# A change to a kernel

A Trainium2 kernel in Tile. Each change is traced through the code before it is run; then its result is given, and at the end why.

## The inputs

From the reference program:

~~~python
D_MODEL = 1024
BATCH = 1
SEQ = 1024
DEPTH = 2
DEC_BATCH = 8
DEC_SEQ = 1
PAST_LEN = 8192
PAGE_SIZE = 128
N_A_LAYERS = (DEPTH + 1) // 2
N_C_LAYERS = DEPTH // 2
A_HEADS = 4
A_DK = 128
A_DV = 128
A_KW = A_HEADS * A_DK
A_WIDTH = A_HEADS * A_DV
A_CHUNK = 32
B_WIDTH = D_MODEL - A_WIDTH
SC_WIDTH = 3
EVEN_SPLITS = (A_KW, 2 * A_KW, 2 * A_KW + A_WIDTH, 2 * A_KW + 2 * A_WIDTH,
               2 * A_KW + 2 * A_WIDTH + B_WIDTH, 2 * A_KW + 2 * A_WIDTH + 2 * B_WIDTH)
IN_EVEN = 2 * A_KW + 2 * A_WIDTH + 3 * B_WIDTH
M_INNER = 2 * D_MODEL
M_HEADDIM = 64
M_HEADS = M_INNER // M_HEADDIM
M_STATE = 128
M_GROUPS = 4
M_HPG = M_HEADS // M_GROUPS
M_CONV = 4
M_CHUNK = 64
M_GN = M_GROUPS * M_STATE
M_CONV_DIM = M_INNER + 2 * M_GN
IN_ODD = M_INNER + M_CONV_DIM + M_HEADS
D_FF = 4 * D_MODEL
EPS = 1e-6
kernel_name = 'hybrid_hgrn2_shortconv_ssd_step'
~~~

The reference program's inputs, by name, type and shape:

~~~text
x_prompt: float32 [1, 1024, 1024]
x_sample: float32 [8, 1, 1024]
c_prompt: float32 [1, 1024]
c_sample: float32 [8, 1024]
state_hgrn: float32 [1, 8, 4, 128, 128]
state_shortconv: float32 [1, 8, 2, 512]
state_ssm: float32 [1, 8, 32, 64, 128]
state_mconv: float32 [1, 8, 3, 3072]
ada_w: float32 [2, 1024, 6144]
ada_b: float32 [2, 6144]
norm_mix: float32 [2, 1024]
norm_mlp: float32 [2, 1024]
norm_final: float32 [1024]
w_in_even: float32 [1, 1024, 3584]
hgrn_lb: float32 [2, 512]
hgrn_gnorm: float32 [1, 128]
sc_w: float32 [1, 3, 512]
w_out_even: float32 [1, 1024, 1024]
w_in_odd: float32 [1, 1024, 5152]
mconv_w: float32 [1, 4, 3072]
mconv_b: float32 [1, 3072]
dt_bias: float32 [1, 32]
a_log: float32 [1, 32]
d_skip: float32 [1, 32]
m_norm: float32 [1, 2048]
w_out_odd: float32 [1, 2048, 1024]
mlp_w1: float32 [2, 1024, 4096]
mlp_w2: float32 [2, 4096, 1024]
~~~

## The kernel

This version passes the check below. Parts that the changes do not touch are left out, as marked.

~~~python
from contextlib import ExitStack
import concourse.bass as bass
import concourse.tile as tile
from concourse import mybir
from concourse._compat import with_exitstack
F32 = mybir.dt.float32
F32R = mybir.dt.float32r
BF16 = mybir.dt.bfloat16
I32 = mybir.dt.int32
AF = mybir.ActivationFunctionType
ALU = mybir.AluOpType
P = 128
D = 1024
KT = 8
T = 1024
NS = 8
TT = T + NS
EPS = 1e-6
NFF = 32
BLK = ((0, 256, 256), (256, 264, 256), (520, 512, 512), (0, 520, 512))
HALF = (0, 0, 1, 0)
HALF_BLKS = ((0, 1), (2,))
HALF_N = (520, 512)
OFF = (0, 256, 0, 0)
GRP = ((0,), (1,), (2,), (0, 1))
W2 = 524
N2, N3E, N3O, N3M = 8, 14, 6, 8
AHEAD = 3
RATE_A, RATE_B, RATE_E = 0.9, 0.7, 1.0
FLUSH = 1
_V = {}
# ... lines 32 to 36 left out
NV = _n
CM = {"ident": (0, 128), "cmask": (128, 128), "dmask": (256, 128), "sel": (384, 16)}
NCM = 400
def unit_order():
    o = []
    head = lambda h: 2 * [("e", h), ("e", 4 + h), ("e", 8 + h), ("e", 12 + h)]
    o += head(0) + head(1) + head(2) + [("eo", 0), ("eo", 1)] + head(3)
    o += [("e", 20), ("e", 24), ("e", 21), ("e", 25), ("eo", 2), ("eo", 3), ("e", 16), ("e", 17)]
    o += [("e", 22), ("e", 26), ("e", 23), ("e", 27), ("eo", 4), ("eo", 5), ("e", 18), ("e", 19), ("eo", 6), ("eo", 7)]
    for l in range(2):
        if l == 1:
            o += odd_order()
        for c in range(NFF // 4):
            o += [(f"w1{l}", 4 * c + j) for j in range(4)] + [(f"w2{l}", 4 * c + j) for j in range(4)]
    return o
def odd_order():
    bcx = lambda i: [("o", 32 + i % 4), ("o", 36 + i % 4)] + [("o", 16 + 4 * (i % 4) + m) for m in range(4)]
    z = lambda i: [("o", 4 * (i % 4) + m) for m in range(4)]
    out = lambda i: [("oo", 4 * (i % 4) + m) for m in range(4)]
    o = [("dt", 0)] + bcx(0)
    for i in range(8):
        if i == 3:
            o += z(3) + out(2) + [("dt", 0)] + bcx(4)
        else:
            o += (bcx(i + 1) if i < 7 else []) + z(i) + (out(i - 1) if i else [])
    return o + out(7)
HX = TT // 2
NPAIR = NFF // 2
LEAD, TAIL = 8, 2
PROD = (1, 6, 7, 5, 2, 4, 3)
ENDS = range(LEAD), range(NPAIR - TAIL, NPAIR)
SPLIT = {p for r in ENDS for p in r}
FRONT = [[(p, q) for p in r for q in (1, 2)] for r in ENDS]
BACK = lambda r, qs=PROD: [(p, q) for p in r for q in qs if p not in SPLIT or q not in (1, 2)]
AREST = (BACK(range(2, NPAIR - TAIL - 2)) + FRONT[1] + BACK(range(NPAIR - TAIL - 2, NPAIR - 1))
         + BACK((NPAIR - 1,), (6, 7, 4, 5, 3)))
AOPS = FRONT[0] + BACK((0, 1), (6, 7)) + BACK((0, 1), (5, 4, 3)) + AREST
APREP = (FRONT[0] + BACK((0,), (6, 7, 4, 3)) + BACK((1,), (6, 7)) + BACK((0, 1), (5,)) + BACK((1,), (4, 3)) + AREST)
APOS = {o: i for i, o in enumerate(APREP)}
def pair_tiles(p):
    return 8 * (p // 4) + p % 4, 8 * (p // 4) + p % 4 + 4
def work_order():
    o = []
    units = unit_order()
    for l in range(2):
        first = units.index((f"w1{l}", 0))
        o += units[:first] if l == 0 else odd_order()
        o += [(f"a{l}", j) for j in range(len(APREP) // 2)]
        for c in range(NFF // 4):
            o += [(f"w2{l}", 4 * c + j) for j in ((2, 3, 0, 1) if c == 0 else range(4))]
    return o
class Background:
    def __init__(self):
        self.gens = []
        self.width, self.rate, self.due = 2, 1.0, 0.0
    def add(self, g, first=False):
        self.gens.insert(0 if first else len(self.gens), g)
        return g
    def step(self, g):
        if next(g, self) is self:
            self.gens.remove(g)
    def tick(self, n=1):
        self.due += n * self.rate
        while self.due >= 1.0:
            self.due -= 1.0
            for g in self.gens[:self.width]:
                self.step(g)
    def drain(self, *which):
        for g in which:
            while g in self.gens:
                self.step(g if self.width == 1 else self.gens[0])
@with_exitstack
def kernel_body(ctx: ExitStack, tc: tile.TileContext, A: dict):
    nc = tc.nc
    V, S, PE = nc.vector, nc.scalar, nc.tensor
    cst = ctx.enter_context(tc.tile_pool(name="cst", bufs=1))
    big = ctx.enter_context(tc.tile_pool(name="big", bufs=1))
    wp = ctx.enter_context(tc.tile_pool(name="wp", bufs=1))
    tp = ctx.enter_context(tc.tile_pool(name="tp", bufs=1))
    dr = ctx.enter_context(tc.tile_pool(name="dr", bufs=1, space=bass.MemoryType.DRAM))
# ... lines 117 to 121 left out
    def phase(ectx, name, n3=0, extra_w=0, nff=2):
        ph.pool = ectx.enter_context(tc.tile_pool(name=name, bufs=1))
        ph.n3, ph.extra_w, ph.nw, ph.nff = n3, extra_w, 0, nff
    def psum(ectx, name, npg=4, npsm=4, npd=0):
        ph.ps = ectx.enter_context(tc.tile_pool(name="ps" + name, bufs=1, space=bass.MemoryType.PSUM))
        ph.npg, ph.npsm, ph.npd = npg, npsm, npd
    def t2(w=W2, dt=F32):
        t = tp.tile([P, W2], dt, name="t2", tag="t2", bufs=N2)
        return t[:, :w]
    def t3(w=W2, dt=F32):
        t = ph.pool.tile([P, W2], dt, name="t3", tag="t3", bufs=ph.n3)
        return t[:, :w]
    def sm(w):
        t = tp.tile([P, 64], F32, name="sm", tag="sm", bufs=6)
        return t[:, :w]
    def pd():
        return ph.ps.tile([P, 2, 512], F32, name="pd", tag="pd", bufs=ph.npd)
    def pg():
        if not ph.npg:
            return pd()[:, 0]
        return ph.ps.tile([P, 512], F32, name="pg", tag="pg", bufs=ph.npg)
    def psm():
        if not ph.npsm:
            return pd()[:, 0]
        return ph.ps.tile([P, 512], F32, name="psm", tag="psm", bufs=ph.npsm)
    def dma(out, in_):
        nc.sync.dma_start(out=out, in_=in_)
    def dma_aux(out, in_):
        tc.keep_in_program_order(nc.gpsimd.dma_start(out=out, in_=in_))
    bg = Background()
    cv = cst.tile([P, NV], F32, name="cv")
    cm = cst.tile([P, NCM], F32, name="cm")
    ct = cst.tile([P, KT, 32], F32, name="ct")
    dma(ct, A["cT"])
    dma(cv, A["cvec"])
    dma(cm, A["cmat"])
    def vec(name, i=0, w=1):
        o = _V[name][0]
        return cv[:, o + i:o + i + w]
# ... lines 161 to 164 left out
    ones = cst.tile([P, P], F32, name="ones")
    V.memset(ones, 1.0)
    scanm = cst.tile([P, 512], BF16, name="scanm")
    V.memset(scanm, 1.0)
    V.memset(scanm.rearrange("p (a t) -> p a t", t=64)[:, :, 0:1], 0.0)
    epst = cst.tile([P, 1], F32, name="epst")
    V.memset(epst, EPS)
    def new_x(dt=F32):
        return big.tile([P, KT, TT], dt, name="x", tag="x")
    x = new_x()
    table = [None]
    def act(out, in_, func, **kw):
        if func in (AF.Exp, AF.Ln):
            if table[0] != "le":
                tc.keep_in_program_order(S.preload_act_table_set("natural_log_exp_and_others"))
                table[0] = "le"
        elif func in (AF.Sigmoid, AF.Silu):
            table[0] = func
        S.activation(out, in_, func, **kw)
    mod = cst.tile([P, 96, 9], F32, name="mod")
    act(ct, ct, AF.Silu)
    def ada_gen(l, alloc, groups, depth=1):
        todo = []
        for g, ch in enumerate(groups):
            if len(ch) == 4:
                todo += [(g, [(c, k) for c in ch]) for k in range(KT)]
            else:
                todo += [(g, [(c, k + r) for c in ch for r in range(2)]) for k in range(0, KT, 2)]
        raws = []
        def load():
            if todo:
                g, parts = todo.pop(0)
                rs = [alloc(512) for _ in range(4)]
                for raw, (c, k) in zip(rs, parts):
                    dma(raw, A["ada"][12 * l + c][:, k * 512:k * 512 + 512])
                raws.append((g, rs, [k for _, k in parts]))
        for _ in range(depth):
            load()
        yield
        for g, ch in enumerate(groups):
            n = KT if len(ch) == 4 else KT // 2
            pt = psm()
            for i in range(n):
                gg, rs, ks = raws.pop(0)
                assert gg == g
                for j in (3, 0, 1, 2):
                    mm = PE.matmul(pt[32 * j:32 * j + 32], ct[:, ks[j]], rs[j], start=i == 0, stop=i == n - 1,
                                   tile_position=(0, 32 * j))
                    if j < 3 or pinned[0]:
                        tc.keep_in_program_order(mm)
                load()
                yield
            st = alloc(512)
            S.copy(st, pt)
            pm = psm()
            for q in range(4):
                mm = PE.transpose(pm[:, q * P:q * P + P], st[:, q * P:q * P + P], ident)
                if pinned[0]:
                    tc.keep_in_program_order(mm)
            d = 4 * (ch[1] - ch[0])
            i0 = 48 * l + 4 * ch[0]
            w = len(ch)
            to = lambda a: a.rearrange("p (j q) b -> p j q b", q=4)[:, ::d // 4]
            bias = vec("adab", i0, d * (w - 1) + 4).rearrange("p (j q) -> p j q", q=4)[:, ::d // 4].unsqueeze(3) \
                .broadcast_to([P, w, 4, 9])
            out = to(mod[:, i0:i0 + d * (w - 1) + 4, :])
            if w == 4:
                V.tensor_add(out, pm.rearrange("p (q j b) -> p j q b", q=4, j=4)[:, :, :, 0:9], bias)
            else:
                pv = pm.rearrange("p (q j r b) -> p r j q b", q=4, j=2, r=2)
                tmp = alloc(72).rearrange("p (j q b) -> p j q b", j=2, q=4)
                V.tensor_add(tmp, pv[:, 0, :, :, 0:9], bias)
                V.tensor_add(out, pv[:, 1, :, :, 0:9], tmp)
            yield
    ada, ada_rate = [iter(())], [1]
    pinned = [False]
    def ada_steps(n):
        for _ in range(n):
            next(ada[0], None)
    def mi(l, comp):
        return l * 48 + comp * 8
    def make_amod(l, comp, nname, a=None, ks=slice(0, KT)):
        if a is None:
            a = cst.tile([P, KT, 9], F32, name="am", tag="am", bufs=2)
        i, n = mi(l, comp) + ks.start, ks.stop - ks.start
        V.tensor_scalar(a[:, ks], mod[:, i:i + n, :], -0.5, -0.5, op0=ALU.mult, op1=ALU.add)
        V.tensor_mul(a[:, ks], a[:, ks], vec(nname, l * 8 + ks.start, n).unsqueeze(2).broadcast_to([P, n, 9]))
        return a
    order = work_order()
    WIDX = {}
    for u in unit_order():
        if u not in WIDX:
            WIDX[u] = len(WIDX)
    wpos = [0]
    units = []
    limit = [0]
    def load_unit(kind, idx):
        raw = wp.tile([P, 1024], F32, name="raw", tag="raw", bufs=2)
        dma(raw, A["W"][WIDX[(kind, idx)]])
        return raw
    asrc = {}
    def operand(l, p, q):
        key = (l, p)
        m1, m2 = pair_tiles(p)
        if key not in asrc:
            r = asrc[key] = {}
            w = load_unit(f"w1{l}", m1)
# ... lines 272 to 275 left out
            r[4] = a22
            r[5], r[6] = t3(512), t3(512)
            V.tensor_add(r[5], a21, a22)
            V.tensor_add(r[6], r[5], a11)
            r["a"] = a11, a12, a21, r[6]
        r = asrc[key]
        if q in (7, 3):
            a11, a12, a21, s2 = r["a"]
            r[q] = t3(512)
            V.tensor_add(r[q], *((a11, a21) if q == 7 else (a12, s2)))
        return r.pop(q)
    def prep(kind, idx, raw=None):
        pool, sfx, n = wp, "", 3
# ... lines 289 to 292 left out
        if (kind[:2], idx) == ("w2", NFF - 1):
            t = big.tile([P, 4160], F32R, name="wx", tag="hB", bufs=2)
            hi, lo = t[:, 0:1024], t[:, 1024:2048]
            raw = load_unit(kind, idx)
            S.copy(hi, raw)
            V.tensor_sub(lo, raw, hi.bitcast(F32))
            return hi, lo
        hi = pool.tile([P, 1024], F32R, name="whi", tag="whi" + sfx, bufs=n)
        lo = pool.tile([P, 1024], F32R, name="wlo", tag="wlo" + sfx, bufs=n)
        if kind[0] == "a":
            l, ops = int(kind[1]), APREP[2 * idx:2 * idx + 2]
            if ops in ([(p, 1), (p, 2)] for p in SPLIT):
                raw = load_unit(f"w1{l}", pair_tiles(ops[0][0])[0])
                S.copy(hi, raw)
                V.tensor_sub(lo, raw, hi.bitcast(F32))
                return hi, lo
            for i in range(2):
                src = operand(l, *ops[i])
                c = slice(512 * i, 512 * i + 512)
                S.copy(hi[:, c], src)
                V.tensor_sub(lo[:, c], src, hi[:, c].bitcast(F32))
            return hi, lo
        if raw is None:
            raw = load_unit(kind, idx)
        S.copy(hi, raw)
        V.tensor_sub(lo, raw, hi.bitcast(F32))
        return hi, lo
    def need(kind, idx):
        i = wpos[0]
        assert order[i] == (kind, idx), (i, order[i], kind, idx)
        wpos[0] += 1
        ada_steps(ada_rate[0])
        while len(units) <= min(i + AHEAD, max(i, limit[0] - 1)):
            units.append(prep(*order[len(units)]))
        u, units[i] = units[i], None
        return u
    def mm3(pt, trip, first=True, last=True):
        n = len(trip)
        for i, (wh, wl, xh, xl) in enumerate(trip):
            mm = PE.matmul(pt, wh, xh, start=first and i == 0, stop=False)
            if pinned[0]:
                tc.keep_in_program_order(mm)
            PE.matmul(pt, wh, xl, start=False, stop=False)
            PE.matmul(pt, wl, xh, start=False, stop=last and i == n - 1)
    def new_h(hf, tag=None):
        n = HALF_N[hf]
        tag = tag or ("hA", "hB")[hf]
        hh = big.tile([P, KT, n], F32R, name="hh", tag=tag, bufs=2, padded_shape=[P, KT, 520])
        hl = big.tile([P, KT, n], F32R, name="hl", tag=tag, bufs=2, padded_shape=[P, KT, 520])
        return hh, hl
    H = [None, None]
    hgen = {}
    def hsl(k, b):
        n, hf, o = BLK[b][1], HALF[b], OFF[b]
        return H[hf][0][:, k, o:o + n], H[hf][1][:, k, o:o + n]
    def h_trip(unit, b, ks=range(KT)):
        hi, lo = unit
        return [(hi[:, k * P:k * P + P], lo[:, k * P:k * P + P]) + hsl(k, b) for k in ks]
    def gemm_h(unit, b):
        pt = pg()[:, :BLK[b][1]]
        mm3(pt, h_trip(unit, b))
        return pt
    def rms(sq, n):
        out = []
        for o, w in ((0, n),) if n <= 512 else ((0, 256), (256, n - 256)):
            pt = psm()
            PE.matmul(pt[:, :w], ones, sq[:, o:o + w], start=True, stop=True)
            out.append((o, w, pt))
        return out
    def newton(pts, n, cnt, l=None):
        l = t2(n) if l is None else l
        v = t2(n)
        for o, w, pt in pts:
            act(l[:, o:o + w], pt[:, :w], AF.Ln, bias=epst, scale=1.0 / cnt)
            S.activation(v[:, o:o + w], pt[:, :w], AF.Identity, bias=epst, scale=1.0 / cnt)
        act(l, l, AF.Exp, scale=-0.5)
        q = t2(n)
        S.activation(q, l, AF.Square)
        V.tensor_mul(q, q, v)
        V.scalar_tensor_tensor(l, q, 3.0, l, op0=ALU.subtract, op1=ALU.mult)
        return l
    class Norm:
        def __init__(self, b):
            self.b, self.acc, self.prev = b, None, None
        def add(self, m):
            s, n, _ = BLK[self.b]
            if self.acc is None:
                self.acc = t2(n)
                S.activation(self.acc, x[:, m, s:s + n], AF.Square)
            else:
                q = t2(n)
                S.activation(q, x[:, m, s:s + n], AF.Square)
                V.tensor_add(self.acc, self.acc, q)
        def rstd(self, r=None):
            s, n, _ = BLK[self.b]
            return newton(rms(self.acc, n), n, D, r)
        def finish(self, am, shi):
            for _ in self.finish_gen(am, shi):
                pass
        def finish_gen(self, am, shi, r=None, k0=0, k1=KT):
            s, n, npr = BLK[self.b]
            if r is None:
                r = self.rstd()
            o = OFF[self.b]
            hh, hl = H[HALF[self.b]]
            def samples():
                nk = k1 - k0
                q = sm(nk * NS).rearrange("p (k b) -> p k b", b=NS)
                V.tensor_mul(q, x[:, k0:k1, 512:520], r[:, npr:n].unsqueeze(1).broadcast_to([P, nk, NS]))
                V.tensor_mul(q, q, am[:, k0:k1, 1:9])
                V.tensor_add(q, q, mod[:, shi + k0:shi + k1, 1:9])
                hs = hh[:, k0:k1, o + npr:o + n]
                S.copy(hs, q)
                V.tensor_sub(hl[:, k0:k1, o + npr:o + n], q, hs.bitcast(F32))
            for k in range(k0, k1):
                if k0 + 1 == k1 - 3 == k and npr < n:
                    samples()
                q = t2(npr)
                V.scalar_tensor_tensor(q, x[:, k, s:s + npr], am[:, k, 0:1], r[:, :npr], op0=ALU.mult, op1=ALU.mult)
                hs = hh[:, k, o:o + npr]
                S.activation(hs, q, AF.Identity, bias=mod[:, shi + k, 0:1])
                V.scalar_tensor_tensor(hl[:, k, o:o + npr], q, mod[:, shi + k, 0:1], hs.bitcast(F32),
                                       op0=ALU.add, op1=ALU.subtract)
                if k % 2:
                    yield
            if k1 - k0 == KT and npr < n:
                samples()
    class Resid:
        def __init__(self, gi):
            self.gi = gi
            self.acc = tp.tile([P, KT, NS], F32, name="racc", tag="racc", bufs=2)
            V.memset(self.acc, 0.0)
        def add(self, m, b, pt):
            s, n, npr = BLK[b]
            V.scalar_tensor_tensor(x[:, m, s:s + npr], pt[:, :npr], mod[:, self.gi + m, 0:1], x[:, m, s:s + npr],
                                   op0=ALU.mult, op1=ALU.add)
            if npr < n:
                V.tensor_add(self.acc[:, m, :], pt[:, npr:n], self.acc[:, m, :])
        def fin_sample(self, m):
            V.tensor_mul(self.acc[:, m, :], self.acc[:, m, :], mod[:, self.gi + m, 1:9])
            V.tensor_add(x[:, m, 512:520], x[:, m, 512:520], self.acc[:, m, :])
    def out_tile(ws, srcs, res, m, b):
        n = BLK[b][1]
        pt = pg()
        mm3(pt[:, :n], [w + s(b) for w, s in zip(ws, srcs)])
        res.add(m, b, pt[:, :n])
    def out_seq(ws, srcs, res):
        seq = [(m, b) for m in range(KT) for b in range(3)]
        seq[:6] = [(0, 0), (0, 1), (1, 0), (1, 1), (0, 2), (1, 2)]
        for i, (m, b) in enumerate(seq):
            out_tile(ws(m), srcs, res, m, b)
            if i % 2:
                bg.tick()
    def late(nm, gen):
        for m in range(KT):
            nm.add(m)
            if m % 2:
                yield
        for _ in range(4):
            yield
        yield from gen
    def out_last(ws, srcs, res, grps, last, lazy=()):
        for g in grps:
            nm = Norm(g) if last(g) else None
            for m in range(KT):
                for b in GRP[g]:
                    out_tile(ws(m), srcs, res, m, b)
                if 1 in GRP[g]:
                    res.fin_sample(m)
                if nm and g not in lazy:
                    nm.add(m)
                if g != 0 or m == 1:
                    bg.tick()
            if nm:
                gen = last(g)(nm)
                hgen[g] = bg.add(late(nm, gen) if g in lazy else gen)
    def rows(units):
        return lambda m: [(hi[:, m * P:m * P + P], lo[:, m * P:m * P + P]) for hi, lo in units]
    def quads(units):
        return lambda m: [(units[m // 2][0][:, c:c + P], units[m // 2][1][:, c:c + P])
                          for c in range(m % 2 * P, 1024, 256)]
    FW = 1040
    def new_ff():
        return (ph.pool.tile([P, FW], F32R, name="ffh", tag="ffh", bufs=ph.nff),
                ph.pool.tile([P, FW], F32R, name="ffl", tag="ffl", bufs=ph.nff))
    def ff_src(ff):
        return lambda b: (ff[0][:, BLK[b][0]:BLK[b][0] + BLK[b][1]], ff[1][:, BLK[b][0]:BLK[b][0] + BLK[b][1]])
    def split_to(hi, lo, src):
        S.copy(hi, src)
        V.tensor_sub(lo, src, hi.bitcast(F32))
    M = {}
    xd = dr.tile([P, KT, TT], F32, name="xd")
    def spill(b):
        s, n, _ = BLK[b]
        for k in range(0, KT, 2):
            dma_aux(xd[:, k:k + 2, s:s + n], x[:, k:k + 2, s:s + n])
    def mlp_norm(nm, am, shi, r=None):
        b = nm.b
        s, n, npr = BLK[b]
        if b == 3:
            M["B1"] = [big.tile([P, KT, HX], F32R, name="hh", tag="hA", bufs=2, padded_shape=[P, KT, 520])
                       for _ in range(2)]
        if r is None:
            r = nm.rstd()
            yield
        if npr < n:
            q = x[:, :, 512:520]
            V.tensor_mul(q, q, r[:, npr:n].unsqueeze(1).broadcast_to([P, KT, NS]))
            V.tensor_mul(q, q, am[:, :, 1:9])
            V.tensor_add(q, q, mod[:, shi:shi + 8, 1:9])
        for k in range(KT):
            q = x[:, k, s:s + npr]
            V.scalar_tensor_tensor(q, q, am[:, k, 0:1], r[:, :npr], op0=ALU.mult, op1=ALU.mult)
            S.activation(q, q, AF.Identity, bias=mod[:, shi + k, 0:1])
            if b == 3:
                split_to(M["B1"][0][:, k], M["B1"][1][:, k], x[:, k, 0:HX])
            if k % 2:
                yield
    def mlp_sums():
        hs = lambda k, i: x[:, k, i * HX:i * HX + HX]
        Q = [big.tile([P, KT, HX], F32R, name="hh", tag="hB", bufs=2, padded_shape=[P, KT, 520]) for _ in range(2)]
        R = [ph.pool.tile([P, KT, HX], F32R, name="hr", tag="hr", bufs=2, padded_shape=[P, KT, 520]) for _ in range(2)]
# ... lines 515 to 533 left out
    def mlp_more_sums():
        hs = lambda k, i: x[:, k, i * HX:i * HX + HX]
        h2 = lambda k, i: x[:, k:k + 2, i * HX:i * HX + HX]
        o2 = lambda t, k: (t[0][:, k:k + 2], t[1][:, k:k + 2])
        Q, R = M["Q"], M["R"]
# ... lines 539 to 544 left out
        for k in range(4):
            V.tensor_sub(ts[k], hs(k, 0), hs(4 + k, 0))
        yield
        X = M["X"] = new_x(F32R)
# ... lines 549 to 553 left out
    def mlp(l, res, last, lorder=(3, 2), more=None):
        nonlocal x
        bg.width = 1
        fd = [dr.tile([P, 2, TT], F32R, name="fd", tag=f"fd{i}") for i in range(NFF)]
# ... lines 558 to 560 left out
        def ff_out(m, half, src, sign):
# ... lines 562 to 564 left out
            if stage[0] is None:
                hi, lo = t2(HX, F32R), t2(HX, F32R)
                split_to(hi, lo, r)
                for i, a in enumerate((hi, lo)):
                    dma_aux(fd[m][:, i, half * HX:half * HX + HX], a)
            else:
# ... lines 571 to 575 left out
        def product(w, q, pt):
            o, (hi, lo) = w
            for hb in range(2):
                c = slice(hb * HX // 2, (hb + 1) * HX // 2)
                mm3(pt[:, hb, 0:HX // 2], [(hi[:, o + k * P:o + k * P + P], lo[:, o + k * P:o + k * P + P],
                                            M[q][k][0][:, c], M[q][k][1][:, c]) for k in range(4)])
        def load_ff(c):
            pool, tag = ((big, "hA"), (ph.pool, "hr"), (big, "hB"), (ph.pool, "hr"), (big, "hB"), (ph.pool, "hr"),
                         (big, "hA"), (ph.pool, "hr"))[c]
            ffs = [pool.tile([P, 4, FW], F32R, name="ffc", tag=tag, bufs=2) for _ in range(2)]
            yield ffs
            for j in range(4):
                for i in range(2):
                    dma_aux(ffs[i][:, j, 0:TT], fd[4 * c + j][:, i])
                    yield
        def kept(p):
            if p in SPLIT and p not in saved:
                saved[p] = t3(HX)
                dma_aux(saved[p], keep[p])
        got, ffs = [], None
        for i, (p, q) in enumerate(AOPS):
# ... lines 597 to 624 left out
            if q == 1:
                U[p, 1] = t2(HX)
                S.copy(v2(U[p, 1]), pv)
                if p in SPLIT:
                    keep[p] = dr.tile([P, HX], F32, name="kept", tag=f"kept{p}")
# ... lines 630 to 662 left out
        NCH = NFF // 4
# ... lines 664 to 682 left out
    lbt = cst.tile([P, 4], F32, name="lbt")
    lbo = cst.tile([P, 4], F32, name="lbo")
    def hgrn_consts():
        e = sm(8)
        mx = sm(4)
        V.tensor_max(mx, vec("lb", 0, 4), vec("lb", 4, 4))
        V.tensor_sub(e[:, 0:4], vec("lb", 0, 4), mx)
        V.tensor_sub(e[:, 4:8], vec("lb", 4, 4), mx)
        act(e, e, AF.Exp)
        V.tensor_add(mx, e[:, 0:4], e[:, 4:8])
        V.reciprocal(mx, mx)
        V.tensor_mul(lbt, e[:, 4:8], mx)
        V.tensor_scalar(lbo, lbt, -1.0, 1.0, op0=ALU.mult, op1=ALU.add)
    gnh = cst.tile([P, 1], F32, name="gnh")
    scs = cst.tile([P, 4, NS, 2], F32, name="scs")
    scp_o = cst.tile([P, 4, 2], F32, name="scp_o")
    def unit_gemm(unit, blks, evac):
        for b in blks:
            pt = gemm_h(unit, b)
            evac(b, OFF[b], BLK[b][1], pt)
            bg.tick(BLK[b][2] // 256)
    def hgrn_gen(h, hf, st, carry, ff):
# ... lines 705 to 707 left out
        if hf == 0:
            stt = ph.pool.tile([P, NS * P], F32, name="hst", tag="hst", bufs=1)
# ... lines 710 to 719 left out
        B = f[:, :512]
        V.tensor_tensor_scan(B, scanm, B, 0.0, op0=ALU.mult, op1=ALU.add)
# ... lines 722 to 775 left out
        if hf == 0:
            vd = dr.tile([NS, P], F32, name="vd", tag="vd", bufs=2)
# ... lines 778 to 842 left out
        V.scalar_tensor_tensor(r, r, gnh, g, op0=ALU.mult, op1=ALU.mult)
# ... lines 844 to 854 left out
                def ev(b, o, n, pt):
                    d = st["new" + name][:, o:o + n]
                    if func is None:
                        S.copy(d, pt)
                    else:
                        act(d, pt, func)
                    if name == "g":
                        V.tensor_mul(d, d, pt)
                    if b != 0:
                        st[name] = st.pop("new" + name)
                return ev
            def run(name, kind_idx, func):
                u = need(*kind_idx)
                unit_gemm(u, HALF_BLKS[hf], evac(name, func))
# ... lines 869 to 872 left out
                def part(i, ks):
                    for k in ks:
                        for b, pt in pts[i]:
                            mm3(pt, h_trip(us[i], b, (k,)), k == 0, k == KT - 1)
# ... lines 877 to 910 left out
        def ev_c(b, o, n, pt):
            S.copy(cgs[HALF[b]][:, o:o + n], pt)
# ... lines 913 to 941 left out
    def conv_gate(outs, ff):
        def ev(b, o, n, pt):
            s = BLK[b][0]
            c = outs[HALF[b]][:, o:o + n]
            V.tensor_mul(c, pt, c)
            split_to(ff[0][:, s:s + n], ff[1][:, s:s + n], c)
        return ev
    def even_mixer(res, last, rest):
# ... lines 950 to 964 left out
        turn = [0]
        def alloc(w):
            turn[0] += 1
            return t2(w) if turn[0] % 2 else t3(w)
        ada[0] = ada_gen(0, alloc, ((6, 7, 8, 9), (10, 11)))
# ... lines 970 to 987 left out
    na = cst.tile([P, 1], F32, name="na")
# ... lines 989 to 991 left out
    def dtile(w=136):
        t = ph.pool.tile([P, 136], F32, name="dtr", tag="dtr", bufs=4)
        return t[:, :w]
    def odd_dt(hf, o):
        u = need("dt", 0)
        nt = 128 if hf else 136
        raw = dtile(nt)
        hs3 = ph.pool.tile([P, 4, P], F32, name="hs3", tag="hs3", bufs=2)
        def ev(b, oo, n, pt):
            r0 = OFF[b] // P
            for rr in range(BLK[b][2] // P):
                r = r0 + rr
                S.activation(raw[32 * r:32 * r + 32, 0:P], pt[32 * r:32 * r + 32, rr * P:rr * P + P], AF.Identity,
                             bias=vec("dtb")[32 * r:32 * r + 32])
            if b == 1:
                S.activation(raw[:, P:nt], pt[:, 256:264], AF.Identity, bias=vec("dtb"))
# ... lines 1008 to 1011 left out
        V.tensor_scalar(q, e, 2.0, None, op0=ALU.add)
# ... lines 1013 to 1018 left out
        V.scalar_tensor_tensor(q, q, 1.0, z, op0=ALU.add, op1=ALU.mult)
        V.tensor_scalar(q, q, 2.0, None, op0=ALU.mult)
        dtt = z
        V.scalar_tensor_tensor(dtt, raw, 0.0, q, op0=ALU.max, op1=ALU.add)
        da = e
        V.tensor_scalar(da, dtt, na, None, op0=ALU.mult)
        cs = raw
        V.tensor_tensor_scan(cs[:, 0:P], ones, da[:, 0:P], 0.0, op0=ALU.mult, op1=ALU.add)
        csd = dr.tile([P, P], F32, name="csd", tag="csd", bufs=2)
# ... lines 1028 to 1030 left out
        esd = dr.tile([P, P], F32, name="esd", tag="esd", bufs=2)
        dma(esd, ecs)
        cdd = dr.tile([P, 1], F32, name="cdd", tag="cdd", bufs=2)
# ... lines 1034 to 1039 left out
        if hf == 0:
            sd = dr.tile([2, 32, NS], F32, name="sd")
# ... lines 1042 to 1045 left out
            o.dts = ph.pool.tile([P, 2, 16, NS], F32, name="dts")
# ... lines 1047 to 1050 left out
        def rest():
            yield
            yield
            pt = psm()
            PE.transpose(pt[:, 0:P], dtt[:, 0:P], ident)
            PE.transpose(pt[:, P:2 * P], cs[:, 0:P], ident)
            PE.transpose(pt[:, 2 * P:3 * P], dl, ident)
            o.nat = hs3[:, 0:3]
            V.tensor_copy(o.nat.rearrange("p a t -> p (a t)"), pt[:, 0:3 * P])
# ... lines 1060 to 1062 left out
        raw = t3(n + 3)
        acc = dst
        w = lambda tap: vec("mcw", tap * 24 + t)
        bias = vec("mcb", t)
# ... lines 1067 to 1070 left out
        def ev(b, o, nb, pt):
            S.copy(raw[:, 3 + o:3 + o + nb], pt)
            S.activation(acc[:, o:o + nb], pt, AF.Identity, bias=bias, scale=w(3))
            if b == 0:
                return
            for tap in (2, 1, 0):
                V.scalar_tensor_tensor(acc[:, 0:512], raw[:, tap:tap + 512], w(tap), acc[:, 0:512],
                                       op0=ALU.mult, op1=ALU.add)
                if b == 1:
                    V.scalar_tensor_tensor(acc[:, 512:520], mst[:, tap, t, :], w(tap), acc[:, 512:520],
                                           op0=ALU.mult, op1=ALU.add)
# ... lines 1082 to 1085 left out
    def odd_bcx(hf, g, o, before):
        par = 4 * (g % 2)
        n = HALF_N[hf]
        dst = [o.bcz[:, par, 0:n], o.bcz[:, par + 1, 0:n]] + [o.xy[:, par + m, 0:n] for m in range(4)]
        ts = [16 + g, 20 + g] + [4 * g + m for m in range(4)]
        for i in range(6):
            if i == 2:
                before()
            odd_conv(hf, ts[i], need("o", 16 + ts[i]), dst[i])
            silus.append(dst[i])
    silus = []
    def flush_silus():
        for d in silus:
            act(d, d, AF.Silu)
        silus.clear()
    def odd_ssd(hf, g, o):
# ... lines 1102 to 1108 left out
        def load(r):
            hs = 32 * r + 8 * g
            Rs = []
            for q in range(2):
                R = t2(512)
                dma(R, o.csd[hs + 4 * q:hs + 4 * q + 4].rearrange("(o h) t -> o (h t)", o=1).broadcast_to([P, 512]))
                Rs.append(R)
            return Rs
        def load_e(r):
            hs = 32 * r + 8 * g
            if hf == 0 and r == 0:
                return None
            E = t2(512)
            for hh in range(2):
                ev = o.esd[hs:hs + 8].rearrange("(m h) t -> h m t", h=2)[hh:hh + 1]
                dma(E[64 * hh:64 * hh + 64].rearrange("p (m t) -> p m t", t=P), ev.broadcast_to([64, 4, P]))
            return E
# ... lines 1126 to 1139 left out
        for r in range(4):
# ... lines 1141 to 1159 left out
            E = load_e(r)
# ... lines 1161 to 1192 left out
    def alternate(*gs):
        gs = list(gs)
        while gs:
            for g in list(gs):
                if next(g, None_) is None_:
                    gs.remove(g)
                else:
                    yield
    None_ = object()
    def odd_sample(g, o):
        par = 4 * (g % 2)
        ds = []
        for i in range(2):
            d = dr.tile([NS, P], F32, name="bcd", tag="bcd", bufs=4)
# ... lines 1207 to 1210 left out
        dx = tp.tile([P, 4, 16], F32, name="dx", tag="dx", bufs=2)
# ... lines 1212 to 1237 left out
    def odd_z(hf, g, o):
        par = 4 * (g % 2)
        n = HALF_N[hf]
        for m in range(4):
            z = o.bcz[:, (2, 3, 6, 7)[m], 0:n]
            def ev(b, oo, nb, pt):
                S.copy(z[:, oo:oo + nb], pt)
            unit_gemm(need("o", 4 * g + m), HALF_BLKS[hf], ev)
            silus.append(z)
    def odd_norm(hf, g, o, srcs, spare=False):
        par = 4 * (g % 2)
        n = HALF_N[hf]
# ... lines 1250 to 1265 left out
        if spare:
            fs = [(t3(512, F32R), t2(512, F32R)) for _ in range(4)]
        else:
            fh = [new_ff(), new_ff()]
# ... lines 1270 to 1278 left out
            def src(b, f=f, f0=f0):
                oo = OFF[b]
                nb = BLK[b][1]
                return f[0][:, f0 + oo:f0 + oo + nb], f[1][:, f0 + oo:f0 + oo + nb]
# ... lines 1283 to 1285 left out
    def odd_mixer(res, norm_half, last):
        nonlocal halo, mst, mxs
        halo = ph.pool.tile([P, 24, 3], F32, name="halo")
        mst = ph.pool.tile([P, 3, 24, NS], F32, name="mst")
        mxs = ph.pool.tile([P, 24, NS], F32, name="mxs")
# ... lines 1291 to 1294 left out
        o.mn = cst.tile([P, 16], F32, name="mn")
        V.tensor_scalar(o.mn, vec("mnorm", 0, 16), -0.5, None, op0=ALU.mult)
        Sp = ph.pool.tile([P, 4, 512], F32, name="ssd_state")
        o.S = [Sp[:, g] for g in range(4)]
        o.xy = big.tile([P, 8, 520], F32, name="xy", tag="hB", bufs=2)
        o.bcz = big.tile([P, 8, 520], F32, name="bcz", tag="hB", bufs=2)
# ... lines 1301 to 1309 left out
            def before():
                if i >= 2:
                    norm(i - 2)
                    bg.drain(ng[i - 2])
# ... lines 1314 to 1318 left out
        def z(i):
            if i >= 1:
                norm(i - 1)
            odd_z(i // 4, i % 4, oh[i // 4])
        def norm(i, spare=False):
            if ng[i] is None:
                bg.drain(ssd[i])
                flush_silus()
                ng[i] = bg.add(odd_norm(i // 4, i % 4, oh[i // 4], srcs[i], spare), True)
                bg.step(ng[i])
                bg.step(ng[i])
# ... lines 1330 to 1351 left out
        for i in range(8):
            if i == 3:
                z(3)
                hb = bg.add(norm_half[0][1](), True)
                out(2)
                bg.drain(hb)
# ... lines 1358 to 1360 left out
            if i == 5:
                bg.add(norm_half[1][0](), True)
            if i < 7:
                bcx(i + 1)
            z(i)
            if i == 7:
                norm(7, True)
                bg.add(norm_half[1][1]())
                bg.rate = RATE_E
# ... lines 1370 to 1378 left out
    def upto(name):
        ends = {"even": [k for k, u in enumerate(order) if u[0] == "eo"][-1] + 1,
                "mlp0": [k for k, u in enumerate(order) if u[0] == "w20"][-1] + 1,
                "odd": [k for k, u in enumerate(order) if u[0] == "oo"][-1] + 1, "mlp1": len(order)}
        limit[0] = ends[name]
    state = {}
    with ExitStack() as e:
        phase(e, "even", n3=N3E)
        psum(e, "even")
        upto("even")
        def load_x(g):
            c = slice(BLK[g][0], BLK[g][0] + BLK[g][1])
            for q in range(2):
                dma(x[:, 4 * q:4 * q + 4, c], A["xT"][:, 4 * q:4 * q + 4, c])
        load_x(3)
        ada[0] = ada_gen(0, t3, ((0, 2), (1, 3)), 3)
        ada_steps(2)
        raws = [wp.tile([P, 1024], F32, name="raw", tag="raw", bufs=2) for _ in range(2)]
        raws.append(ph.pool.tile([P, NS * P], F32, name="hst", tag="hst", bufs=1))
        first = [(wp.tile([P, 1024], F32R, name="whi", tag="whi", bufs=3),
                  wp.tile([P, 1024], F32R, name="wlo", tag="wlo", bufs=3)) for _ in range(3)]
        def halves(c):
            for u in range(3):
                dma(raws[u][:, c], A["W"][WIDX[order[u]]][:, c])
        def split(c):
            for (hi, lo), raw in zip(first, raws):
                tc.keep_in_program_order(S.copy(hi[:, c], raw[:, c]))
                V.tensor_sub(lo[:, c], raw[:, c], hi[:, c].bitcast(F32))
        halves(slice(0, 512))
        nm = Norm(3)
        for m in range(KT):
            nm.add(m)
        ada_steps(1)
        r = nm.rstd()
        ada_steps(2)
        split(slice(0, 512))
        ada_steps(1)
        units.extend(first)
        H[0], H[1] = new_h(0), new_h(1)
        am = make_amod(0, 1, "nmix", ks=slice(0, 4))
        for _ in nm.finish_gen(am, mi(0, 0), r, 0, 4):
            pass
        def rest():
            halves(slice(512, 1024))
            for _ in range(4):
                ada_steps(1)
                yield
            split(slice(512, 1024))
            ada_steps(1)
            make_amod(0, 1, "nmix", am, slice(4, 8))
            for _ in nm.finish_gen(am, mi(0, 0), r, 4, 8):
                pass
            load_x(2)
            raw = load_unit(*order[3])
            ada_steps(99)
            ada[0] = ada_gen(0, t3, ((4, 5),), 3)
            ada_steps(1)
            yield raw
        def second():
            nm = Norm(2)
            for m in range(KT):
                nm.add(m)
                if m % 2:
                    yield
            yield from nm.finish_gen(am, mi(0, 0))
        hgen[2] = bg.add(second())
        def to_mlp0(b):
            def gen(nm):
                if b == 3:
                    state["am"] = make_amod(0, 4, "nmlp")
                spill(b)
                yield from mlp_norm(nm, state["am"], mi(0, 3))
            return gen
        even_mixer(Resid(mi(0, 2)), to_mlp0, rest)
    def to_odd(b):
        def gen(nm):
            state["am1"] = make_amod(1, 1, "nmix")
            H[0] = new_h(0)
            yield from nm.finish_gen(state["am1"], mi(1, 0))
        return gen if b == 3 else None
    with ExitStack() as e:
        phase(e, "mlp0", n3=N3M)
        psum(e, "mlp0", 0, 0, 4)
        upto("mlp0")
        turn = [0]
        def alloc(w):
            turn[0] += 1
            return t2(w) if turn[0] % 2 else t3(w)
        mlp(0, Resid(mi(0, 5)), to_odd, more=lambda: ada_gen(1, alloc, ((0, 1, 2, 3), (4, 5, 6, 7), (8, 9, 10, 11))))
        bg.drain(*bg.gens)
    def half_norm(b, hf, tag, amod, comp):
        r = []
        def sums():
            if state.get(amod) is None:
                state[amod] = make_amod(1, 4, "nmlp")
            nm = Norm(b)
            for m in range(KT):
                nm.add(m)
                if m % 2:
                    yield
            r.append(nm)
            r.append(nm.rstd(ph.pool.tile([P, W2], F32, name="rh", tag="rh", bufs=1)[:, :BLK[b][1]]))
        def finish():
            if comp:
                spill(b)
                yield
                yield from mlp_norm(r[0], state[amod], mi(1, comp), r[1])
            else:
                H[hf] = new_h(hf, tag)
                yield from r[0].finish_gen(state[amod], mi(1, comp), r[1])
        return sums, finish
    def to_mlp1(nm):
        spill(2)
        hgen[2] = bg.add(mlp_norm(nm, state["am2"], mi(1, 3)))
    with ExitStack() as e:
        phase(e, "odd", n3=N3O)
        psum(e, "odd")
# ... lines 1496 to 1498 left out
    nf = cst.tile([P, KT], F32, name="nf")
    V.tensor_scalar(nf, vec("nfin", 0, 8), -0.5, None, op0=ALU.mult)
    def to_out(nm):
        s, n, _ = BLK[nm.b]
        r = nm.rstd()
        yield
        for m in range(KT):
            y = x[:, m, s:s + n]
            V.scalar_tensor_tensor(y, y, nf[:, m:m + 1], r, op0=ALU.mult, op1=ALU.mult)
            if m % 2:
                dma(A["o_y"][m - 1:m + 1, :, s:s + n].rearrange("m p t -> p m t"), x[:, m - 1:m + 1, s:s + n])
                yield
    with ExitStack() as e:
        phase(e, "mlp1", n3=N3M)
        psum(e, "mlp1", 0, 0, 4)
# ... lines 1514 to 1516 left out
_OUTS = {"o_y": (KT, P, TT), "o_hgp": (4, P, P), "o_hgs": (4, P, NS * P), "o_scp": (P, 4, 2), "o_scs": (P, 4, NS, 2),
         "o_ssp": (4, P, 512), "o_sss": (16, P, NS * P), "o_mcp": (P, 24, 3), "o_mcs": (P, 3, 24, NS)}
def pack(inputs):
    import numpy as np
    I = {k: np.asarray(v) for k, v in inputs.items()}
    f = np.ascontiguousarray
# ... lines 1523 to 1529 left out
    aw = I["ada_w"]
    out["ada"] = f(aw.reshape(2, KT, P, 12, 512).transpose(0, 3, 2, 1, 4).reshape(24, P, KT * 512))
    ch = lambda a: a.reshape(-1, P).T
    cols = {"adab": ch(I["ada_b"]), "nmix": ch(I["norm_mix"]), "nmlp": ch(I["norm_mlp"]), "nfin": ch(I["norm_final"]),
            "lb": ch(I["hgrn_lb"]), "gn": ch(I["hgrn_gnorm"]), "scw": ch(I["sc_w"]), "mcw": ch(I["mconv_w"]),
            "mcb": ch(I["mconv_b"]), "mnorm": ch(I["m_norm"]), "dtb": np.tile(I["dt_bias"][0], 4)[:, None],
            "alog": np.tile(I["a_log"][0], 4)[:, None],
# ... lines 1537 to 1549 left out
    dtw = np.tile(wo[:, 5120:5152], (1, 4))
# ... lines 1551 to 1558 left out
    W = np.empty((len(seen), P, 1024), np.float32)
# ... lines 1560 to 1567 left out
def unpack(r):
    import numpy as np
    f = np.ascontiguousarray
    y = r["o_y"].reshape(D, TT).T
# ... lines 1572 to 1581 left out
def kernel(**inputs):
    import concourse.bacc as _bacc
    import concourse.tile as _tile
    from concourse import mybir as _mybir
    from concourse.bass_utils import run_bass_kernel_spmd as _run
    arrays = pack(inputs)
    nc = _bacc.Bacc("TRN2", target_bir_lowering=False, num_devices=1)
    aps = {}
    for name, a in arrays.items():
        aps[name] = nc.dram_tensor(name, a.shape, _mybir.dt.from_np(a.dtype), kind="ExternalInput").ap()
    for name, shape in _OUTS.items():
        aps[name] = nc.dram_tensor(name, shape, _mybir.dt.float32, kind="ExternalOutput").ap()
# ... lines 1594 to 1598 left out
~~~

## The check

Each version is built for the chip and then run in the instruction-level simulator with its race detector on. The run must end, and the outputs must be finite and agree with the reference within bounds. A version can fail by a data race, a semaphore race, a deadlock, NaN or inf, wrong values, a read of memory that it has not written, or a refusal by the build. The simulator fills memory that was never written with NaN and refuses most reads of bytes that still belong to an earlier tile. Tile gives a tile its slot at its first write; tiles of one tag take their slots in the order in which the code first writes them, while other ready work may be reordered; a deadlock over slots is found when the kernel is built.

## Change 1, to the kernel above

~~~diff
--- before.py
+++ after.py
@@ -144,8 +144,11 @@
         if not ph.npsm:
             return pd()[:, 0]
         return ph.ps.tile([P, 512], F32, name="psm", tag="psm", bufs=ph.npsm)
+    pinned, pinned_sp = [False], [True]
     def dma(out, in_):
-        nc.sync.dma_start(out=out, in_=in_)
+        ins = nc.sync.dma_start(out=out, in_=in_)
+        if pinned_sp[0]:
+            tc.keep_in_program_order(ins)
     def dma_aux(out, in_):
         tc.keep_in_program_order(nc.gpsimd.dma_start(out=out, in_=in_))
     bg = Background()
@@ -183,7 +186,7 @@
         S.activation(out, in_, func, **kw)
     mod = cst.tile([P, 96, 9], F32, name="mod")
     act(ct, ct, AF.Silu)
-    def ada_gen(l, alloc, groups, depth=1):
+    def ada_gen(l, alloc, groups, depth=1, alloc2=None):
         todo = []
         for g, ch in enumerate(groups):
             if len(ch) == 4:
@@ -214,7 +217,7 @@
                         tc.keep_in_program_order(mm)
                 load()
                 yield
-            st = alloc(512)
+            st = (alloc2 or alloc)(512)
             S.copy(st, pt)
             pm = psm()
             for q in range(4):
@@ -232,12 +235,11 @@
                 V.tensor_add(out, pm.rearrange("p (q j b) -> p j q b", q=4, j=4)[:, :, :, 0:9], bias)
             else:
                 pv = pm.rearrange("p (q j r b) -> p r j q b", q=4, j=2, r=2)
-                tmp = alloc(72).rearrange("p (j q b) -> p j q b", j=2, q=4)
+                tmp = (alloc2 or alloc)(72).rearrange("p (j q b) -> p j q b", j=2, q=4)
                 V.tensor_add(tmp, pv[:, 0, :, :, 0:9], bias)
                 V.tensor_add(out, pv[:, 1, :, :, 0:9], tmp)
             yield
     ada, ada_rate = [iter(())], [1]
-    pinned = [False]
     def ada_steps(n):
         for _ in range(n):
             next(ada[0], None)
@@ -410,9 +412,10 @@
                 q = t2(npr)
                 V.scalar_tensor_tensor(q, x[:, k, s:s + npr], am[:, k, 0:1], r[:, :npr], op0=ALU.mult, op1=ALU.mult)
                 hs = hh[:, k, o:o + npr]
-                S.activation(hs, q, AF.Identity, bias=mod[:, shi + k, 0:1])
-                V.scalar_tensor_tensor(hl[:, k, o:o + npr], q, mod[:, shi + k, 0:1], hs.bitcast(F32),
-                                       op0=ALU.add, op1=ALU.subtract)
+                i1 = S.activation(hs, q, AF.Identity, bias=mod[:, shi + k, 0:1])
+                i2 = V.scalar_tensor_tensor(hl[:, k, o:o + npr], q, mod[:, shi + k, 0:1], hs.bitcast(F32),
+                                            op0=ALU.add, op1=ALU.subtract)
+                self.done = i1, i2
                 if k % 2:
                     yield
             if k1 - k0 == KT and npr < n:
@@ -1391,7 +1394,13 @@
             for q in range(2):
                 dma(x[:, 4 * q:4 * q + 4, c], A["xT"][:, 4 * q:4 * q + 4, c])
         load_x(3)
-        ada[0] = ada_gen(0, t3, ((0, 2), (1, 3)), 3)
+        slots = []
+        def alloc0(w):
+            if not slots:
+                t = big.tile([P, 4160], F32, name="t", tag="hB", bufs=2)
+                slots.extend(t[:, 512 * i:512 * i + 512] for i in range(8))
+            return slots.pop(0)
+        ada[0] = ada_gen(0, alloc0, ((0, 2),), 4, t3)
         ada_steps(2)
         raws = [wp.tile([P, 1024], F32, name="raw", tag="raw", bufs=2) for _ in range(2)]
         raws.append(ph.pool.tile([P, NS * P], F32, name="hst", tag="hst", bufs=1))
@@ -1402,9 +1411,11 @@
                 dma(raws[u][:, c], A["W"][WIDX[order[u]]][:, c])
         def split(c):
             for (hi, lo), raw in zip(first, raws):
-                tc.keep_in_program_order(S.copy(hi[:, c], raw[:, c]))
+                S.copy(hi[:, c], raw[:, c])
                 V.tensor_sub(lo[:, c], raw[:, c], hi[:, c].bitcast(F32))
         halves(slice(0, 512))
+        ada1 = ada_gen(0, t3, ((1, 3),), 3)
+        next(ada1)
         nm = Norm(3)
         for m in range(KT):
             nm.add(m)
@@ -1414,17 +1425,22 @@
         split(slice(0, 512))
         ada_steps(1)
         units.extend(first)
-        H[0], H[1] = new_h(0), new_h(1)
+        H[0] = new_h(0)
         am = make_amod(0, 1, "nmix", ks=slice(0, 4))
         for _ in nm.finish_gen(am, mi(0, 0), r, 0, 4):
             pass
         def rest():
-            halves(slice(512, 1024))
-            for _ in range(4):
+            ada[0] = ada1
+            for i in range(4):
                 ada_steps(1)
+                if i == 0:
+                    halves(slice(512, 1024))
                 yield
-            split(slice(512, 1024))
+            act_done, dve_done = nm.done
+            with tc.issue_after(act_done.ins), tc.issue_after(dve_done.ins):
+                split(slice(512, 1024))
             ada_steps(1)
+            H[1] = new_h(1)
             make_amod(0, 1, "nmix", am, slice(4, 8))
             for _ in nm.finish_gen(am, mi(0, 0), r, 4, 8):
                 pass
@@ -1433,6 +1449,7 @@
             ada_steps(99)
             ada[0] = ada_gen(0, t3, ((4, 5),), 3)
             ada_steps(1)
+            pinned_sp[0] = False
             yield raw
         def second():
             nm = Norm(2)
~~~

### Trace

1. The diff, hunk by hunk.
 - `pinned, pinned_sp = [False], [True]` is defined earlier, and `dma` now pins each SP transfer while `pinned_sp[0]` is true.
 - `ada_gen` gains `alloc2`, used for `st` and, in the two-chunk branch, `tmp`. The old `pinned` line goes.
 - `finish_gen` stores its last ScalarE and VectorE instructions in `self.done`.
 - The first `ada_gen` takes group (0, 2) only, at depth 4, with raws from tag `hB` and `st`/`tmp` from `t3`.
 - The `S.copy` in `split` loses its pin. A second generator `ada1` for group (1, 3) is started from `t3`.
 - `H[1] = new_h(1)` moves into `rest()`. There `ada[0] = ada1`, `halves(512:1024)` follows the first ada step, and `split` runs under two `issue_after` blocks. `pinned_sp[0] = False` comes before `yield raw`.

2. Name order. `dma` reads `pinned_sp` at its first call, `dma(ct, A["cT"])`, after the assignment in the same function. `ada_gen` and `mm3` read `pinned[0]` through the closure, from the same single list. Nothing printed rebinds `pinned`. Closed by the new assignment standing above `def dma`.

3. Count of `alloc0`. For `((0, 2),)` the chunk tuple has length 2, so `todo` holds k = 0, 2, 4, 6: four entries of four raws. Depth 4 asks for 16 pieces of 512.
 The first call makes a tile [P, 4160] F32 and cuts pieces 0:512 up to 3584:4096. The ninth call makes a second tile, and the sixteenth empties it. Two tiles, and `hB` has `bufs=2`. Does a later `load()` ask for a third? After depth 4 `todo` is empty, so `if todo:` skips. `st` and `tmp` use `t3` through `alloc2`. No third tile.
 Columns 4096:4160 are never written, but no piece covers them, so no NaN is read.
 A tile is 4160 * 4 = 16640 bytes, as is the padded [P, 8, 520] tile of that tag, so space does not grow.

4. Is the operand legal and filled? `PE.matmul(pt[32*j:...], ct[:, ks[j]], rs[j], ...)` takes an SBUF F32 moving operand of 512 columns, starting at a multiple of 2048 bytes. Each piece is written whole by its own DMA of 512 columns before the matmul in code order, so the tracked dependence covers it. The output is 512 fp32, one bank, which agrees with the Trainium skill's PSUM page.

5. Generator steps. `ada_steps(2)`: the first enters and issues 16 loads, the second does i = 0. After `next(ada1)`, `ada_steps(1)` does i = 1, `ada_steps(2)` does i = 2 and 3, and the next `ada_steps(1)` does the copy, transposes and adds. For g = (0, 2), d = 8 and i0 = 0, so `mod` columns 0:4 and 8:12 are written.
 `make_amod(0, 1, ..., ks=slice(0, 4))` reads 8:12, and `finish_gen(..., 0, 4)` reads shift columns 0:4. Both are written.

6. `ada1`. `next(ada1)` runs three loads (12 raws) and stops at the first `yield`, before `psm()`, so it holds no PSUM. In `rest()`, four steps do i = 0..3 and the step after `split` evacuates: i0 = 4, d = 8, columns 4:8 and 12:16. These are what `make_amod(..., slice(4, 8))` and `finish_gen(..., 4, 8)` need.
 Could `need()` call `ada_steps` before `rest()` starts? It would touch the finished first generator, and `next(ada[0], None)` returns None. Extra steps inside `rest()` only advance `ada1` earlier. The values hold either way.

7. `t3` slots: `N3E = 14`. Twelve raws of `ada1`, then `st` (13) and `tmp` (14). At i = 0 of `ada1` the fourth load wants tiles 15 to 18. By that point in code order `st` and `tmp` have been read, and raws 1 to 4 have been read by the four matmuls standing before `load()`: six slots are free. On entering `rest()` the live set from ada is 12 raws. The old code held 12 raws of group (1, 3) there too: load position 3 ahead. So the demand on hidden `t3` users is unchanged.

8. The moved `H[1]`. Does anything reach it while None? `second()` runs `finish_gen`, which reads `hh, hl = H[HALF[self.b]]`, with HALF[2] = 1, when that code runs. Its first work is `nm.add(m)` on x columns 520:1032, loaded by `load_x(2)`, which `rest()` traces after `H[1] = new_h(1)`. It also needs `am` columns 4:8 from `rest()`. A working order in the old code therefore has `second()` after that part of `rest()`. The body of even_mixer is partly left out, but an earlier visit would already have read unwritten x. `hsl` looks `H` up on each call, so no stale None is captured there.

9. `hB` reuse. The order of first writes is raw tile 1, raw tile 2, then `hh`, `hl` of H[1] in `second()`. The raw tiles have their last readers in matmuls i = 0..3 of the first generator, all traced before `rest()`. A write to H[1] waits for the release on those PE reads. The old H[1] pair kept both slots until the half-1 gemms, so no other `hB` tile could be in use in that span.

10. Pinned SP transfers: can they close a cycle? In code order: constants, x block 3, 16 raws, three first halves, 12 raws of `ada1`, then in `rest()` four raws, three second halves, `load_x(2)`, `load_unit(*order[3])` and the (4, 5) raws.
 The four raws wait on earlier-traced readers of the slots they take. The second halves write tiles already placed. `load_unit` takes a `raw` slot of two, freed by the second `split`, traced before it. The (4, 5) loads come after `ada_steps(99)` has exhausted `ada1`. Every wait points backward in the code, and first writes within a tag keep code order, so the earliest unissued instruction can always go. Left-out transfers in between would be pinned at their own place, also backward.

11. `issue_after`. `nm` in `rest()` is the outer `Norm(3)`; `second()` has its own local `nm`. `nm.done` was set at k = 3 by the first `finish_gen` loop, before even_mixer is called. `split` issues ScalarE copies and VectorE subtracts, each tied to an earlier instruction on its own engine: backward edges only. NoSync orders issue, not data, but the data edges raw to copy to sub are tracked separately. Whether the returned object has `.ins` is not printed; this remains a small build risk.

12. Unpinned `S.copy`. Could it read raw halves early, or pass an activation table load harmfully? The read is tracked against the DMA, and the Trainium skill's ScalarE page states copy is in every table set. In the first `split` the halves 0:512 come from `halves(slice(0, 512))`, and the second writes the disjoint 512:1024. The `hi` tiles keep their three slots from the first write.

13. Moving `halves(512:1024)` after the first step still leaves it before `split(slice(512, 1024))`. Hidden code that calls `part` must read k 4..7 only after `rest()` splits; the four yields before that split are unchanged in number.

14. Weighing. No fault is met. The riskiest new access is H[1] written into slots that held ada raws. It is closed by `todo` being empty after 16 pieces, and by those matmuls being traced before `new_h(1)`. Left over are the unseen lines and the `.ins` attribute. The forecast is a pass.

Verdict before the run: it passes the check (chance of passing: 88 in 100).

### Result

The version passed the check.

## Why change 1 passed

A near version read memory that it had not written, or went out of bounds:

~~~text
RuntimeError: Attempt to read data for sbuf tensor mod_83 (id: 13) accessed memory that's uninitialized
~~~

From that version to this one:

~~~diff
--- before.py
+++ after.py
@@ -1,4 +1,3 @@
 from contextlib import ExitStack
-from itertools import chain
 import concourse.bass as bass
 import concourse.tile as tile
@@ -146,6 +145,9 @@
             return pd()[:, 0]
         return ph.ps.tile([P, 512], F32, name="psm", tag="psm", bufs=ph.npsm)
+    pinned, pinned_sp = [False], [True]
     def dma(out, in_):
-        nc.sync.dma_start(out=out, in_=in_)
+        ins = nc.sync.dma_start(out=out, in_=in_)
+        if pinned_sp[0]:
+            tc.keep_in_program_order(ins)
     def dma_aux(out, in_):
         tc.keep_in_program_order(nc.gpsimd.dma_start(out=out, in_=in_))
@@ -239,5 +241,4 @@
             yield
     ada, ada_rate = [iter(())], [1]
-    pinned = [False]
     def ada_steps(n):
         for _ in range(n):
@@ -1400,5 +1401,5 @@
                 slots.extend(t[:, 512 * i:512 * i + 512] for i in range(8))
             return slots.pop(0)
-        ada[0] = chain(ada_gen(0, alloc0, ((0, 2),), 4, t3), ada_gen(0, t3, ((1, 3),), 3))
+        ada[0] = ada_gen(0, alloc0, ((0, 2),), 4, t3)
         ada_steps(2)
         raws = [wp.tile([P, 1024], F32, name="raw", tag="raw", bufs=2) for _ in range(2)]
@@ -1414,4 +1415,6 @@
                 V.tensor_sub(lo[:, c], raw[:, c], hi[:, c].bitcast(F32))
         halves(slice(0, 512))
+        ada1 = ada_gen(0, t3, ((1, 3),), 3)
+        next(ada1)
         nm = Norm(3)
         for m in range(KT):
@@ -1428,7 +1431,9 @@
             pass
         def rest():
-            halves(slice(512, 1024))
-            for _ in range(4):
+            ada[0] = ada1
+            for i in range(4):
                 ada_steps(1)
+                if i == 0:
+                    halves(slice(512, 1024))
                 yield
             act_done, dve_done = nm.done
@@ -1445,4 +1450,5 @@
             ada[0] = ada_gen(0, t3, ((4, 5),), 3)
             ada_steps(1)
+            pinned_sp[0] = False
             yield raw
         def second():
~~~

The easiest place to break is the step count of the second modulation group. `make_amod(0, 1, "nmix", am, slice(4, 8))` reads `mod` columns 12 to 15, which only the evacuation of group (1, 3) writes.

A fresh `ada_gen` spends its first `next` on loads and stops at a bare `yield`. Then come four matmul steps and one evacuation step. The passing version pays the load step outside the count with `ada1 = ada_gen(0, t3, ((1, 3),), 3)` and `next(ada1)`. After `ada[0] = ada1`, four `ada_steps(1)` run i = 0 to 3 and the fifth, after `split`, writes columns 4 to 7 and 12 to 15.

The near version joined two generators with `chain(...)`. Six steps use up the first. On the printed calls, the four in `rest()` then do the second's loads and i = 0, 1, 2; the fifth does i = 3. The evacuation is not yet traced when `make_amod` reads `mod`. This fits the message, which names `mod_83` as uninitialized; that the reader is this `make_amod` is likely, since the message names no instruction.

The deciding rule comes from the code and the message: Tile orders a read only after writes traced before it, and the simulator refuses most reads of bytes never written.

On a chip. No chip run of this version is shown, and a pass in the simulator leaves that open.

The trace in hindsight. The forecast was right. Steps 5 and 6 decided it: they counted the load-only step of `ada1` separately and placed the evacuation before the second `make_amod`. The run settles the `.ins` doubt of step 11, since the build accepted it, and shows that the pinned SP transfers of step 10 close no cycle. Steps 7, 8, 10 and 13 leaned partly on left-out lines: hidden `t3` users, when `second()` is advanced, transfers in between, and when k 4 to 7 are read. The pass supports them for this schedule only.

To carry over. When one generator is split in two or chained, count every `next` including the load-only first one, and check that the step which writes each column is traced before the line that reads it.
